# A change to a kernel

A Trainium2 kernel in raw Bass. Each change is traced through the code before it is run; then its result is given, and at the end why.

## The inputs

From the reference program:

~~~python
D_MODEL = 1024
BATCH = 1
SEQ = 256
DEPTH = 2
GRID_W = 64
CTX_LEN = 256
M_HEADS = 4
M_DQK = 128
M_DV = 256
M_CHUNK = 64
M_QK = M_HEADS * M_DQK
M_V = M_HEADS * M_DV
M_GATES = 2 * 2 * M_HEADS
A_HEADS = 8
A_KV_HEADS = 2
A_GROUP = A_HEADS // A_KV_HEADS
A_HD = 128
A_Q = A_HEADS * A_HD
A_KV = A_KV_HEADS * A_HD
Q_BLOCK = 128
ROPE_THETA = 10000.0
C_WIDTH = D_MODEL
CONV_K = 3
D_FF = 4 * D_MODEL
N_MOD = 6
EPS = 1e-6
COL_SIZES = (M_QK, M_QK, M_V, M_V, M_GATES, A_Q, A_KV, A_KV, C_WIDTH, C_WIDTH, C_WIDTH, D_MODEL, D_MODEL, D_MODEL)
IN_COLS = sum(COL_SIZES)
kernel_name = 'hybrid_mlstm_gqa_shortconv_prefix_block'
_drawn_inputs = setup_inputs
def setup_inputs(seed: int = 0) -> dict:
    key = jax.random.key(seed)
    ks = jax.random.split(key, 24)
    nrm = jax.random.normal
    f32 = jnp.float32
    ib = 0.1 * nrm(ks[8], (DEPTH, 2, 1, M_HEADS), f32)
    fb = 3.0 + jnp.linspace(0.0, 3.0, M_HEADS, dtype=f32)[None, None, None, :] + 0.1 * nrm(ks[9], (DEPTH, 2, 1, M_HEADS), f32)
    return {
        'x': nrm(ks[0], (BATCH, SEQ, D_MODEL), f32),
        'c': nrm(ks[1], (BATCH, D_MODEL), f32),
        'ctx': nrm(ks[2], (BATCH, CTX_LEN, D_MODEL), f32),
        'c_ctx': nrm(ks[3], (D_MODEL,), f32),
        'w_ada': nrm(ks[4], (DEPTH, D_MODEL, N_MOD * D_MODEL), f32) * (0.5 * D_MODEL ** -0.5),
        'b_ada': 0.02 * nrm(ks[5], (DEPTH, N_MOD * D_MODEL), f32),
        'norm1': 1.0 + 0.05 * nrm(ks[6], (DEPTH, D_MODEL), f32),
        'norm2': 1.0 + 0.05 * nrm(ks[7], (DEPTH, D_MODEL), f32),
        'w_in': nrm(ks[10], (DEPTH, D_MODEL, IN_COLS), f32) * D_MODEL ** -0.5,
        'mlstm_gate_b': jnp.concatenate([ib, fb], axis=2),
        'mlstm_norm': 1.0 + 0.05 * nrm(ks[11], (DEPTH, M_V), f32),
        'q_norm': 1.0 + 0.05 * nrm(ks[12], (DEPTH, A_HD), f32),
        'k_norm': 1.0 + 0.05 * nrm(ks[13], (DEPTH, A_HD), f32),
        'conv_w': nrm(ks[14], (DEPTH, CONV_K, C_WIDTH), f32) * CONV_K ** -0.5,
        'w_proj_m': nrm(ks[15], (DEPTH, M_V, D_MODEL), f32) * M_V ** -0.5,
        'w_proj_a': nrm(ks[16], (DEPTH, A_Q, D_MODEL), f32) * A_Q ** -0.5,
        'w_proj_c': nrm(ks[17], (DEPTH, C_WIDTH, D_MODEL), f32) * C_WIDTH ** -0.5,
        'w_out': nrm(ks[18], (DEPTH, D_MODEL, D_MODEL), f32) * D_MODEL ** -0.5,
        'w_up': nrm(ks[19], (DEPTH, D_MODEL, D_FF), f32) * D_MODEL ** -0.5,
        'w_down': nrm(ks[20], (DEPTH, D_FF, D_MODEL), f32) * D_FF ** -0.5,
        'final_norm': 1.0 + 0.05 * nrm(ks[21], (D_MODEL,), f32),
    }
def setup_inputs(seed=0):
    import zlib
    import numpy as np
    out = dict(_drawn_inputs(seed))
    spreads = {}
    factors = {'mlstm_norm': 8.0, 'q_norm': 8.0, 'k_norm': 8.0}
    for name, (base, spread) in spreads.items():
        noise = np.random.default_rng([zlib.crc32(name.encode()), seed]).standard_normal(out[name].shape)
        drawn = base * np.exp(spread * noise) if base else spread * noise
        out[name] = __import__('jax').numpy.asarray(drawn.astype(out[name].dtype))
    for name, factor in factors.items():
        out[name] = (out[name] * factor).astype(out[name].dtype)
    return out
~~~

## The kernel

This version passes the check below. Parts that the changes do not touch are left out, as marked.

~~~python
from contextlib import ExitStack
import numpy as np
import concourse.bass as bass
from concourse import mybir
F32 = mybir.dt.float32
F32R = mybir.dt.float32r
ALU = mybir.AluOpType
ACT = mybir.ActivationFunctionType
AX = mybir.AxisListType.X
P = 128
D = 1024
KT = D // P
DEPTH = 2
CTX = 256
LAT = 256
TOK = CTX + LAT
TT = TOK // P
GRID_W = 64
MH, MQK, MV = 4, 128, 256
AH, AKV, AHD = 8, 2, 128
CONV_K = 3
FF = 4 * D
PC = 256
NB = PC // P
NC = D // PC
EPS = 1e-6
ROPE_THETA = 10000.0
RAW = 3
# ... lines 29 to 34 left out
ROW_ADA, ROW_N1, ROW_N2, ROW_MN, ROW_CONV, ROW_QN, ROW_KN = 0, 48, 56, 64, 72, 96, 97
ROWS = 98
BACK = [1, 0, 3, 2]
def make_constants():
    ident = np.eye(P, dtype=np.float32)
    rot = np.zeros((P, P), np.float32)
# ... lines 41 to 50 left out
    ang = (pos[d // 64][:, :] * inv[d % 32][:, None]).astype(np.float32)
    sel = np.zeros((P, 4, 8), np.float32)
    for g in range(2):
# ... lines 54 to 61 stand in the diff
    elif s < CTX // P:
        out = [(0, P * (s + 1)), (CTX, TOK)]
# ... lines 64 to 71 left out
    at, res = 0, []
# ... lines 73 to 80 left out
def make_plan():
    plan = []
    def panel(kind, l, c, b=0):
        plan.append(dict(k="panel", kind=kind, l=l, c=c, b=b))
    def step(k, l, **kw):
        plan.append(dict(k=k, l=l, **kw))
# ... lines 87 to 117 stand in the diff
                step("qrot", l, j=j - 3)
            if 2 <= j <= 6:
                step("qbc", l, j=j - 2)
            if 1 <= j <= 5:
                step("qss", l, j=j - 1)
        seq = [("gate", c // 2, 0) if c % 2 == 0 else ("proj", c // 2, 0) for c in range(2, 8)]
# ... lines 124 to 139 stand in the diff
                step("probs", l, h=i - 1)
            if i < AH:
# ... lines 142 to 144 left out
        for c in range(NC):
            if c:
                panel("gate", l, c, 1)
            panel("proj", l, c, 1)
        for c in range(NC):
# ... lines 150 to 157 stand in the diff
                for j in range(NC - 1):
                    step("msplit", l, j=j)
            panel("proj", l, c, 2)
# ... lines 161 to 177 stand in the diff
    for st in plan:
# ... lines 179 to 187 stand in the diff
        uses[bank] += 1
    start = dict(k="start", l=0, u={})
    for name in range(3):
        use(start, f"par{name}", name)
    for kt in range(KT):
# ... lines 193 to 205 stand in the diff
            use(st, "f", 3)
        elif k == "gate_cols":
# ... lines 208 to 214 left out
        elif k == "value":
            for tt in range(TT) if st["l"] < DEPTH - 1 else range(CTX // P, TT):
                for d in range(2):
                    use(st, (tt, d), (2 * tt + d) % 4)
# ... lines 219 to 224 stand in the diff
            use(st, 0, 0)
# ... lines 226 to 228 left out
        elif k in ("scores", "probs"):
# ... lines 230 to 237 left out
PLAN, NPANELS, NSPLIT = make_plan()
PANELS = [st for st in PLAN if st["k"] == "panel"]
def panel_no(kind, l, c, b=0):
    return next(st["p"] for st in PANELS if (st["kind"], st["l"], st["c"], st["b"]) == (kind, l, c, b))
def trunk(nc, x, c, ctx_in, c_ctx, w_ada, b_ada, norm1, norm2, w_in, gate_b, mnorm, qnorm, knorm, conv_w,
          w_pm, w_pa, w_pc, w_out, w_up, w_down, fnorm, consts, out):
    ctx = ExitStack()
    with ctx:
        place = {}
        base = (nc.sbuf_base + 63) // 64 * 64
        def at(name, shape, dt, offset):
            return nc.alloc_sbuf_tensor_at(name, shape, dt, offset=base + offset)
        K16 = KT * TOK * 4
        o = 0
        xT = at("xT", [P, KT, TOK], F32, o); o += K16
        hH = at("hH", [P, KT, TOK], F32R, o); o += K16
        hL = at("hL", [P, KT, TOK], F32R, o); o += K16
        raw = at("raw", [P, RAW, KT, PC], F32, o); o += RAW * KT * PC * 4
        wH = at("wH", [P, 2, KT, PC], F32R, o); o += 2 * KT * PC * 4
        wL = at("wL", [P, 2, KT, PC], F32R, o); o += 2 * KT * PC * 4
        Y = o
# ... lines 259 to 261 left out
        rows = {n: at(n, [16, TOK], F32, Y + i * TOK * 4) for i, n in enumerate(names)}
# ... lines 263 to 272 left out
        T = o
        vaug = at("vaug", [P, TT, MH, MV + 1], F32, T)
        EP = at("EP", [P, 2, EPW], F32, T + 16448)
# ... lines 276 to 313 stand in the diff
        gain = at("gain", [P, KT, 2], F32, o); o += 64
        amax = at("amax", [P, 4], F32, o); o += 32
# ... lines 316 to 324 stand in the diff
            return ctx.enter_context(nc.semaphore(name))
# ... lines 326 to 328 left out
        s_raw = [sem(f"raw_loaded{i}") for i in range(RAW)]
        s_out = sem("out_stored")
        wH_ready = sem("weights_high_ready")
        wL_ready = sem("weights_rest_ready")
        panel_done = sem("panel_done")
        slot_free = [sem(f"slot_free{i}") for i in range(2)]
        full = [sem(f"bank_full{i}") for i in range(4)]
        free = [sem(f"bank_free{i}") for i in range(4)]
        s_const = sem("constants_ready")
        s_silu = sem("silu_ready")
        s_cexp = sem("c_exp_ready")
        s_xt = sem("x_turned")
        s_par = sem("params_ready")
# ... lines 342 to 347 stand in the diff
        ot_ready = sem("h_turned_scaled")
        wLv_ready = sem("weights_rest_vector_ready")
        sq_ready = sem("squares_ready")
        sq_used = sem("squares_used")
        hf_ready = sem("h_float_ready")
        hH_ready = sem("h_high_ready")
        h_ready = sem("h_ready")
# ... lines 355 to 357 left out
        wgH_ready = sem("gate_w_high_ready")
        wg_ready = sem("gate_w_ready")
        g_ready = sem("gates_tok_ready")
# ... lines 361 to 386 left out
        gate_exp = sem("gate_exp_ready")
# ... lines 388 to 397 left out
        def cols(l):
            return slice(0, TOK) if l < DEPTH - 1 else slice(CTX, TOK)
# ... lines 400 to 418 left out
        y_no, h_no = {}, {}
        n_y = n_h_ = n_x = 0
        x_no = {}
        for st in PLAN:
# ... lines 423 to 435 left out
            elif k == "panel" and st["kind"] in ("wo", "down"):
                x_no[l, st["kind"], st["b"], st["c"]] = n_x; n_x += 1
# ... lines 438 to 449 stand in the diff
                br = "mac"[b]
# ... lines 451 to 455 left out
            n = 2 if kind == "up" else 1
# ... lines 457 to 463 stand in the diff
            b, n = u
            eng.wait_ge(full[b], n + 1)
            return pc[:, b, :]
        n_fin = KT * 2 * DEPTH
# ... lines 468 to 476 stand in the diff
            sp.dma_start(con[:, :], consts).then_inc(s_small, 16)
# ... lines 478 to 489 left out
            for st in PLAN:
# ... lines 491 to 502 left out
                if st["k"] != "panel":
# ... lines 504 to 515 stand in the diff
                sp.wait_ge(f_ready, tt + 1)
                sp.dma_start(ov[:, tt, :], f_out[:, tt, :]).then_inc(s_out, 16)
            sp.wait_ge(s_out, 32)
        @block.tensor
        def _(pe):
            def claim(u):
                b, n = u
                if n:
                    pe.wait_ge(free[b], n)
                return pc[:, b, :]
            def filled(ins, u):
                ins.then_inc(full[u[0]], 1)
            def run_panel(st):
                p, kind, l = st["p"], st["kind"], st["l"]
# ... lines 530 to 548 stand in the diff
                    for tt in range(TT):
                        dst = pp[:, slot, tt // 2, (tt % 2) * PC:(tt % 2 + 1) * PC]
# ... lines 551 to 571 left out
            for st in PLAN:
# ... lines 573 to 575 left out
                elif k == "start":
# ... lines 577 to 582 left out
                    for kt in range(KT):
                        b = claim(u[f"x{kt}"])
# ... lines 585 to 627 stand in the diff
                    for name, g in (("i", 0), ("f", 1)):
# ... lines 629 to 759 left out
                elif k == "final":
                    for i in range(4):
                        b = claim(u[i])
                        pe.wait_ge(hf_ready, n_fin + 4 * (i % 2) + 4)
                        tt, half = i // 2, i % 2
# ... lines 765 to 769 left out
        def _(act):
            def split(st):
# ... lines 772 to 790 stand in the diff
                        split(nx)
                    kind, p, c_, b_ = st["kind"], st["p"], st["c"], st["b"]
                    slot = p % 2
# ... lines 794 to 844 left out
                    elif kind == "up":
                        act.wait_ge(panel_done, p + 1)
                        no = y_no[l, "up", b_, c_]
                        act.wait_ge(y_ready, no)
                        act.activation(y_tmp[:, :, ts_], src, ACT.Relu).then_inc(up_ready, 1)
# ... lines 850 to 874 stand in the diff
                    t0 = 0 if j == 0 else cols(l).start // P
                    act.activation(q_sd.rearrange("p (b t) -> p b t", b=NB)[:, :, t0:TT],
                                   b[:, 0:NB * TT].rearrange("p (b t) -> p b t", b=NB)[:, :, t0:TT],
                                   ACT.Sqrt, bias=eps).then_inc(qsd_ready, 1)
                elif k == "apply":
                    ts_ = slice(0, TOK) if not (l == DEPTH - 1 and st["n"] == 2) else cols(l)
                    if st["n"] == 2:
                        act.wait_ge(panel_done, panel_no("wo", l, NC - 1) + 1)
                    elif l:
                        act.wait_ge(panel_done, panel_no("up", l - 1, NC - 1, 3) + 1)
                    for kt in range(KT):
# ... lines 886 to 900 stand in the diff
                    h = st["h"]
# ... lines 902 to 905 left out
                    for d in range(2):
                        b = bank(act, u[f"m{d}"])
                        for s, row in enumerate(packed(l, d)):
                            for a, e, off in row:
                                last = act.activation(EP[:, d, off:off + e - a], b[:, a:e], ACT.Exp, scale=-1.0,
                                                      bias=g_col[:, d, s, d * MH + h:d * MH + h + 1])
# ... lines 912 to 961 left out
                elif k == "msplit":
                    j = st["j"]
                    act.wait_ge(m_ready, (l * 3 + 2) * NC + j + 1)
                    act.wait_ge(panel_done, panel_no("gate", l, NC - 1, 2) + 1)
                    act.activation(hH[:, 2 * j:2 * j + 2, cols(l)], merged[:, 2 * j:2 * j + 2, cols(l)],
# ... lines 967 to 972 stand in the diff
            def split(st):
                p, s = st["p"], st["s"]
                pool.wait_ge(wH_ready, s + 1)
                pool.tensor_tensor(wL[:, s % 2, 0:KP, :], raw[:, p % RAW, 0:KP, :], wH[:, s % 2, 0:KP, :].bitcast(F32),
                                   ALU.subtract).then_inc(wL_ready, 1)
# ... lines 978 to 988 stand in the diff
                    kind, c_, b_ = st["kind"], st["c"], st["b"]
# ... lines 990 to 998 left out
                    elif kind == "cc" and c_ == 0:
# ... lines 1000 to 1002 left out
                        pool.memset(c_u[:, :, :, LAT + 1:LAT + 2], 0.0).then_inc(cpad, 1)
                    elif kind == "cb":
                        y_rest(y_no[l, "c", c_], y_tmp[:, :, ts_], slice(2 * c_, 2 * c_ + 2), ts_)
                    elif kind == "up":
# ... lines 1007 to 1019 stand in the diff
                        pool.memset(rows["ones"][0:8, :], 1.0).then_inc(orow, 1)
                elif k == "weigh":
                    h = st["h"]
                    pool.wait_ge(P_ready, l * MH + h + 1)
# ... lines 1024 to 1045 left out
        def _(dve):
            count = [0]
            def link(ins):
                count[0] += 1
                ins.then_inc(dchain, 1)
                dve.wait_ge(dchain, count[0])
            def start_link(ins):
                count[0] += 1
                ins.then_inc(dchain, 1)
            def freed(ins, u):
                ins.then_inc(free[u[0]], 1)
            def split(st):
                p, s = st["p"], st["s"]
                dve.wait_ge(wH_ready, s + 1)
                dve.tensor_tensor(wL[:, s % 2, KP:KT, :], raw[:, p % RAW, KP:KT, :], wH[:, s % 2, KP:KT, :].bitcast(F32),
                                  ALU.subtract).then_inc(wLv_ready, 1)
            n_norm = 0
            for st in PLAN:
                k, l, u = st["k"], st["l"], st["u"]
                if k == "start":
# ... lines 1066 to 1076 left out
                    dve.tensor_copy(c2[:, :, 1], pars[2][:, 8:16]).then_inc(s_par, 1)
                    dve.wait_ge(s_par, 2)
                    dve.sem_inc(s_par, 1)
                    dve.wait_ge(s_cexp, 1)
# ... lines 1081 to 1086 stand in the diff
                    for kt in range(KT - 4, KT):
                        dve.wait_ge(free[u[f"x{kt}"][0]], u[f"x{kt}"][1] + 1)
                    dve.sem_inc(s_xt, KT)
                elif k == "panel":
# ... lines 1091 to 1094 left out
                    slot = p % 2
                    ts_ = cols(l)
# ... lines 1097 to 1111 stand in the diff
                        done = mv_ready if kind == "mv" else av_ready
                        dve.tensor_copy(dst, pp[:, slot, :, :].rearrange("p b (t n) -> p (b t) n", t=2)).then_inc(done, 1)
                        dve.wait_ge(done, MH * l + c_ + 1 if kind == "mv" else l + 1)
                        dve.sem_inc(slot_free[slot], 1)
                    elif kind == "proj":
                        dve.wait_ge(panel_done, p + 1)
                        dst = merged[:, 2 * c_:2 * c_ + 2, ts_] if b_ == 0 else gs[:, :, ts_]
# ... lines 1119 to 1165 left out
                    elif kind in ("wo", "down"):
# ... lines 1167 to 1176 left out
                                    start_link(i)
                        i.then_inc(x_ready, 1)
# ... lines 1179 to 1192 stand in the diff
                    ts_ = slice(0, TOK) if full_ else cols(l)
# ... lines 1194 to 1199 left out
                    for kt in range(KT):
                        link(dve.tensor_tensor(n_t[:, kt % 2, ts_], xT[:, kt, ts_], n_r[:, ts_], ALU.mult))
                        if kt >= 4:
                            dve.wait_ge(h_ready, h_no[l, n] + kt - 3)
                        for hs, v in hv:
                            i = dve.tensor_scalar(n_h[:, kt % 4, hs], n_t[:, kt % 2, hs], gain[:, kt, v:v + 1],
                                                  modT[:, l, sh + kt, v:v + 1], ALU.mult, ALU.add)
# ... lines 1207 to 1219 stand in the diff
                    dve.sem_inc(free[u["g"][0]], 1)
                    dve.tensor_copy(rows["g_back"][:, 0:CTX], rows["g_rows"][:, CTX - 1::-1]).then_inc(gr_ready, 1)
                    dve.tensor_copy(rows["g_back"][:, CTX:TOK], rows["g_rows"][:, TOK - 1:CTX - 1:-1]).then_inc(gr_ready, 1)
                elif k == "gate_sel":
                    R = {n: t[0:8, :] for n, t in rows.items()}
                    dve.wait_ge(s_wg, 80 * (l + 1))
                    b = bank(dve, u["f"])
                    freed(dve.tensor_scalar(R["f_pre"], b[0:8, :], gb[0:8, 1:2], None, ALU.add), u["f"])
# ... lines 1228 to 1233 stand in the diff
                    dve.wait_ge(orow, l + 1)
                    link(dve.tensor_tensor_scan(R["F_run"], R["ones"], R["log_f"], 0.0, ALU.mult, ALU.add))
# ... lines 1236 to 1243 left out
                    for nm, fr in (("M_back", "M_run"), ("a_back", "a_run")):
# ... lines 1245 to 1247 left out
                            start_link(i)
# ... lines 1249 to 1254 stand in the diff
                elif k == "gate_cols":
# ... lines 1256 to 1375 left out
                elif k == "probs":
# ... lines 1377 to 1383 left out
                    dve.sem_inc(pT_ready, 1)
                elif k == "final":
                    ts_ = cols(DEPTH)
                    for kt in range(KT):
# ... lines 1388 to 1395 stand in the diff
                        if i % 2 == 0:
                            start_link(j)
                            dve.wait_ge(dchain, count[0])
# ... lines 1399 to 1412 left out
def kernel(**inputs):
# ... lines 1414 to 1419 left out
    for name in _INS:
        a = _np.ascontiguousarray(inputs[name])
        arrays[f"in_{name}"] = a
        args.append(nc.dram_tensor(f"in_{name}", a.shape, _mybir.dt.from_np(a.dtype), kind="ExternalInput").ap())
    arrays["constants"] = make_constants()
    args.append(nc.dram_tensor("constants", (P, CONST_COLS), F32, kind="ExternalInput").ap())
    args.append(nc.dram_tensor("out", (1, LAT, D), F32, kind="ExternalOutput").ap())
    trunk(nc, *args)
    return _run(nc, [arrays], core_ids=[0]).results[0]["out"]
~~~

## The check

Each version is built for the chip and then run in the instruction-level simulator with its race detector on. The run must end, and the outputs must be finite and agree with the reference within bounds. A version can fail by a data race, a semaphore race, a deadlock, NaN or inf, wrong values, a read of memory that it has not written, or a refusal by the build. The simulator fills memory that was never written with NaN and refuses most reads of bytes that still belong to an earlier tile. The race detector takes semaphore waits and drains, with what follows from them, as order. Queue order serves between TensorE's matmuls and transposes, except in the row-tile case below; on another engine it does not order a compute instruction's write after an earlier compute instruction's read, whatever the distance. It also counts as data races, when nothing orders them, two engines on one PSUM bank and 32-partition quadrant, reads included; two matmuls from different row tiles of one tiling mode into one bank and quadrant; and two Pool instructions in which different Q7 cores both read or both write the same 16 partitions, the cores being counted from each operand's start partition. A wait on an engine's compute instruction covers its earlier compute instructions. Most reads of SBUF or PSUM bytes last written under another tensor's name are refused, padding included.

## Change 1, to the kernel above

~~~diff
--- before.py
+++ after.py
@@ -54,8 +54,10 @@
         for dr in range(2):
             for h in range(MH):
                 sel[dr * 8 + g * 4 + h, g * 2 + dr, dr * 4 + h] = 1.0
-    return np.concatenate([ident, rot, np.cos(ang), np.sin(ang), sel.reshape(P, 32)], axis=1).astype(np.float32)
-CONST_COLS = P + P + LAT + LAT + 32
+    add = np.zeros((P, 2), np.float32)
+    add[[0, 2], 0] = add[[1, 3], 1] = 1.0
+    return np.concatenate([ident, rot, np.cos(ang), np.sin(ang), sel.reshape(P, 32), add], axis=1).astype(np.float32)
+CONST_COLS = P + P + LAT + LAT + 32 + 2
 def spans(l, d, s):
     if d == 0:
         out = [(P * s, TOK)]
@@ -87,31 +89,49 @@
     def ada(l, a, b):
         for c in range(a, b):
             panel("ada", l, c)
-    ada(0, 0, 8)
+            if c % NC == NC - 1:
+                owed.append((l, c // NC))
+    def settle():
+        while owed:
+            l, m = owed.pop(0)
+            step("adaturn", l, m=m)
+    owed = []
     for l in range(DEPTH):
         more = l < DEPTH - 1
-        step("ss", l, n=1)
-        if l:
-            ada(l, 4, 8)
-        step("spread", l, n=1)
+        if l == 0:
+            for j in range(NC):
+                step("squares", l, n=1, j=j)
+            ada(0, 0, 8)
+        else:
+            ada(l, 3, 8)
+        settle()
         step("apply", l, n=1)
         step("gate_tok", l)
         panel("mk", l, 0)
-        step("gate_rows", l)
+        step("gate_sel", l)
         panel("mk", l, 1)
-        step("gate_sel", l)
+        step("gate_exp", l)
         panel("mq", l, 0)
+        step("gate_scan", l)
         panel("mq", l, 1)
+        step("gate_e", l)
+        panel("mv", l, 0)
+        step("gate_e2", l)
+        panel("mv", l, 1)
         step("gate_cols", l)
-        for h in range(MH):
-            panel("mv", l, h)
+        panel("mv", l, 2)
+        panel("mv", l, 3)
         for h in range(MH):
             step("weigh", l, h=h)
             panel("mo", l, h)
             ada(l, 8 + h, 9 + h)
+            if h:
+                step("turn", l, h=h - 1)
             step("value", l, h=h)
-            step("turn", l, h=h)
-        stream = [("ak", 0), ("aq", 0), ("aq", 1), ("aq", 2), ("aq", 3), ("av", 0), ("gate", 0), ("proj", 0)]
+        panel("av", l, 0)
+        settle()
+        step("turn", l, h=MH - 1)
+        stream = [("ak", 0), ("aq", 0), ("aq", 1), ("aq", 2), ("aq", 3), ("gate", 0), ("proj", 0)]
         for j, (kind, c) in enumerate(stream):
             panel(kind, l, c)
             if j >= 3:
@@ -124,16 +144,20 @@
         for i in range(AH + 2):
             if i < 6:
                 panel(seq[i][0], l, seq[i][1], 0)
-                ada(l, 12 + i, 13 + i)
+                settle()
+                if i == 0:
+                    step("qrot", l, j=4)
+                if i % 2:
+                    ada(l, 12 + i // 2, 13 + i // 2)
             elif i == 6:
-                ada(l, 18, 19)
                 panel("gate", l, 0, 1)
             elif i == 7:
-                ada(l, 19, 20)
-                if more:
-                    ada(l + 1, 0, 1)
-            elif more:
-                ada(l + 1, i - 7, i - 6)
+                ada(l, 15, 17)
+                settle()
+            elif i == 8:
+                ada(l, 17, 18)
+            elif i == 9:
+                ada(l, 18, 19)
             if i >= 2:
                 step("attend", l, h=i - 2)
             if 1 <= i <= AH:
@@ -150,8 +174,8 @@
             panel("cc", l, c)
             panel("cu", l, c)
             panel("cb", l, c)
-            if more and c == 0:
-                ada(l + 1, 3, 4)
+            if more and c < 3:
+                ada(l + 1, c, c + 1)
         for c in range(NC):
             panel("gate", l, c, 2)
             if c == NC - 1:
@@ -161,17 +185,20 @@
         step("msplit", l, j=NC - 1)
         for c in range(NC):
             panel("wo", l, c)
-        step("ss", l, n=2)
-        ada(l, 20, 24)
-        step("spread", l, n=2)
+            if c:
+                step("squares", l, n=2, j=c - 1)
+        step("squares", l, n=2, j=NC - 1)
+        ada(l, 19, 24)
+        settle()
         step("apply", l, n=2)
         for g in range(FF // D):
             for c in range(NC):
                 panel("up", l, c, g)
             for c in range(NC):
                 panel("down", l, c, g)
-    step("ss", DEPTH, n=1)
-    step("spread", DEPTH, n=1)
+                if g == FF // D - 1 and c:
+                    step("squares", l + 1, n=1, j=c - 1)
+        step("squares", l + 1, n=1, j=NC - 1)
     step("final", DEPTH)
     p = s = 0
     uses = [0, 0, 0, 0]
@@ -179,9 +206,8 @@
         if st["k"] == "panel":
             st["p"] = p
             p += 1
-            if st["kind"] != "ada":
-                st["s"] = s
-                s += 1
+            st["s"] = s
+            s += 1
         st["u"] = {}
     def use(st, name, bank):
         st["u"][name] = (bank, uses[bank])
@@ -193,13 +219,14 @@
         use(start, f"x{kt}", kt % 4)
     for st in plan:
         k = st["k"]
-        if k == "ss":
+        if k == "squares" and st["j"] == 0:
             use(st, "ss", 3)
-        elif k == "spread":
-            use(st, "r", 2)
+            norm_use = st["u"]
+        elif k == "squares":
+            st["u"] = norm_use
+        elif k == "adaturn":
+            use(st, 0, 2)
         elif k == "gate_tok":
-            use(st, "g", 0)
-        elif k == "gate_rows":
             use(st, "g", 1)
         elif k == "gate_sel":
             use(st, "i", 2)
@@ -219,6 +246,8 @@
         elif k == "turn":
             use(st, 0, 0)
             use(st, 1, 1)
+        elif k == "gate_scan":
+            st["u"] = next(q for q in plan if q["k"] == "gate_sel" and q["l"] == st["l"])["u"]
         elif k == "qss":
             use(st, 0, 3)
         elif k == "qbc":
@@ -276,38 +305,40 @@
         sig_o = at("sig_o", [P, 2, NB, TOK], F32, T + 26688)
         y_tmp = at("y_tmp", [P, NB, TOK], F32, T + 34944)
         junk = at("junk", [P, MV], F32, T + 39040)
-        g_tok = at("g_tok", [P, TT, 16], F32, T + 40064)
         g_col = at("g_col", [P, 4, TT, 8], F32, T + 40320)
         mstat = at("mstat", [P, TT, 6], F32, T + 40832)
         mss = at("mss", [P, TT], F32, T + 40960)
         mrs = at("mrs", [P, TT], F32, T + 41024)
         w_gate = at("w_gate", [P, KT, 16], F32, T + 41088)
-        wgH = at("wgH", [P, KT, 16], F32R, T + 41600)
-        wgL = at("wgL", [P, KT, 16], F32R, T + 42112)
-        gb = at("gb", [8, 2], F32, T + 42624)
+        wgH = at("wgH", [P, KT, P], F32R, T + 26688)
+        wgL = at("wgL", [P, KT, P], F32R, T + 30784)
+        gb = at("gb", [8, 2], F32, T + 41600)
         v_a = at("v_a", [P, TT, PC], F32, T)
         k_a = at("k_a", [P, NB, TOK], F32, T + 4096)
         q_a = at("q_a", [P, AH, TOK], F32, T + 8192)
         pr = at("pr", [P, 6 * 256], F32, T + 24576)
         prT = at("prT", [P, 6 * 256], F32, T + 30720)
         q_sq = at("q_sq", [P, NB, TOK], F32, T + 30720)
-        q_t = at("q_t", [P, NB, LAT], F32, T + 40960)
+        q_t = at("q_t", [P, NB, LAT], F32, T + 36864)
         c_sb = at("c_sb", [P, NB, TOK], F32, T)
         c_u = at("c_u", [P, NB, 2, LAT + 2], F32, T + 4096)
         c_acc = at("c_acc", [P, NB, 2, LAT], F32, T + 8256)
-        n_sq = at("n_sq", [P, 2, TOK], F32, T)
-        n_t = at("n_t", [P, 2, TOK], F32, T + 6144)
-        n_h = at("n_h", [P, 4, TOK], F32, T + 10240)
-        f_out = at("f_out", [P, 2, D], F32, T + 20480)
+        n_sq = at("n_sq", [P, 2, 2, TOK], F32, T)
+        n_r = at("n_r", [P, TOK], F32, T + 8192)
+        n_t = at("n_t", [P, 2, TOK], F32, T + 10240)
+        n_h = at("n_h", [P, 4, TOK], F32, T + 14336)
+        f_out = at("f_out", [P, 2, D], F32, T + 22528)
         par_rows = [at(f"par_rows{i}", [P, P], F32, T + 30720 + 512 * i) for i in range(3)]
-        o = T + 43008
+        o = T + 41664
         gs = at("gs", [P, NB, TOK], F32, o); o += NB * TOK * 4
         con = at("con", [P, CONST_COLS], F32, o); o += (CONST_COLS * 4 + 31) // 32 * 32
         small = at("small", [P, 32], F32, o); o += 128
         mean_d, mean_h, eps = small[:, 0:1], small[:, 1:2], small[:, 2:3]
-        n_sd, n_rs = small[:, 4:8], small[:, 8:12]
         q_sd, q_rs = small[:, 16:24], small[:, 24:32]
-        pars = [at(f"pars{i}", [P, P], F32, o + 512 * i) for i in range(3)]; o += 1536
+        pars = [at(f"pars{i}", [P, P if i < 2 else 24], F32, o + 512 * i) for i in range(3)]; o += 1120
+        ada_rows = at("ada_rows", [4, D], F32, o); o += 4 * D
+        c_win = at("c_win", [P, KT * 4 + P], F32R, o); o += 640
+        cHL = c_win[:, 0:KT * 4].rearrange("p (k n) -> p k n", n=4)
         modT = at("modT", [P, 2, 48, 2], F32, o); o += 768
         c2 = at("c2", [P, KT, 2], F32, o); o += 64
         c2e = at("c2e", [P, KT, 2], F32, o); o += 64
@@ -316,9 +347,10 @@
         anb = at("anb", [P, 4], F32, o); o += 32
         asum = at("asum", [P, 4], F32, o); o += 32
         ars = at("ars", [P, 4], F32, o); o += 32
+        pairs = con[:, CONST_COLS - 2:CONST_COLS]
         ident, rot = con[:, 0:P], con[:, P:2 * P]
         ropeC, ropeS = con[:, 2 * P:2 * P + LAT], con[:, 2 * P + LAT:2 * P + 2 * LAT]
-        sel = con[:, 2 * P + 2 * LAT:CONST_COLS].rearrange("p (g m) -> p g m", g=4)
+        sel = con[:, 2 * P + 2 * LAT:CONST_COLS - 2].rearrange("p (g m) -> p g m", g=4)
         pp = ctx.enter_context(nc.psum_tensor("pp", [P, 2, NB, TOK], F32))
         pc = ctx.enter_context(nc.psum_tensor("pc", [P, 4, TOK], F32))
         def sem(name):
@@ -342,6 +374,11 @@
         x_ready = sem("x_pair_ready")
         sd_ready = sem("deviation_ready")
         rs_ready = sem("reciprocal_ready")
+        ada_copied = sem("ada_rows_copied")
+        mod_ready = sem("modulation_ready")
+        s_cz = sem("c_window_zeroed")
+        cH_ready = sem("c_high_ready")
+        wgz_ready = sem("gate_w_zeroed")
         qsd_ready = sem("q_deviation_ready")
         qrs_ready = sem("q_reciprocal_ready")
         mrs_ready = sem("h_deviation_ready")
@@ -438,12 +475,10 @@
         taken = [no for key, no in sorted(y_no.items(), key=lambda kv: kv[1]) if key[1] != "a"]
         yf_of = {no: i for i, no in enumerate(taken)}
         def x_needed(st):
-            l, n = st["l"], st["n"]
-            if l == 0 and n == 1:
-                return 0
+            l, n, j = st["l"], st["n"], st["j"]
             if n == 2:
-                return x_no[l, "wo", 0, NC - 1] + 1
-            return x_no[l - 1, "down", FF // D - 1, NC - 1] + 1
+                return x_no[l, "wo", 0, j] + 1
+            return x_no[l - 1, "down", FF // D - 1, j] + 1
         def operand(st):
             kind, l, c, b = st["kind"], st["l"], st["c"], st["b"]
             if kind == "proj":
@@ -457,7 +492,7 @@
             return hH, hL, h_ready, lambda kt: h_no[l, n] + kt + 1
         def next_panel(st):
             p = st["p"] + 1
-            return PANELS[p] if p < NPANELS and "s" in PANELS[p] else None
+            return PANELS[p] if p < NPANELS else None
         def raw_arrived(eng, p):
             eng.wait_ge(s_raw[p % RAW], 16 * (p // RAW + 1))
         def bank(eng, u, what=None):
@@ -468,9 +503,9 @@
         dchain = sem("vector_chain")
         def spans_tt(l):
             return list(range(TT)) if l < DEPTH - 1 else list(range(CTX // P, TT))
-        def norm_tiles(st):
+        def norm_cols(st):
             only_latent = st["l"] == DEPTH or (st["l"] == DEPTH - 1 and st["n"] == 2)
-            return range(CTX // P, TT) if only_latent else range(TT)
+            return slice(CTX, TOK) if only_latent else slice(0, TOK)
         block = ctx.enter_context(nc.Block())
         @block.sync
         def _(sp):
@@ -504,12 +539,8 @@
                     continue
                 p = st["p"]
                 if p >= RAW:
-                    old = PANELS[p - RAW]
-                    if "s" in old:
-                        sp.wait_ge(wL_ready, old["s"] + 1)
-                        sp.wait_ge(wLv_ready, old["s"] + 1)
-                    else:
-                        sp.wait_ge(panel_done, old["p"] + 1)
+                    sp.wait_ge(wL_ready, p - RAW + 1)
+                    sp.wait_ge(wLv_ready, p - RAW + 1)
                 sp.dma_start(raw[:, p % RAW, :, :], panel_source(st)).then_inc(s_raw[p % RAW], 16)
             ov = out[0].rearrange("(t p) d -> p t d", p=P)
             for tt in range(2):
@@ -530,19 +561,19 @@
                 slot = p % 2
                 if p >= 2:
                     pe.wait_ge(slot_free[slot], p // 2)
-                if kind == "ada":
-                    raw_arrived(pe, p)
-                    if p == 0:
-                        pe.wait_ge(s_silu, 1)
-                    for b in range(NB):
-                        for kt in range(KT):
-                            last = pe.matmul(pp[:, slot, b, 0:2], raw[:, p % RAW, kt, b * P:(b + 1) * P], c2[:, kt, :],
-                                             start=kt == 0, stop=kt == KT - 1)
-                    last.then_inc(panel_done, 1)
-                    return
                 ws = st["s"] % 2
                 pe.wait_ge(wL_ready, st["s"] + 1)
                 pe.wait_ge(wLv_ready, st["s"] + 1)
+                if kind == "ada":
+                    if p == 0:
+                        pe.wait_ge(s_silu, 2)
+                    for kt in range(KT):
+                        four = c_win[:, 4 * kt:4 * kt + P]
+                        for part in (wH, wL):
+                            last = pe.matmul(pp[:, slot, 0, 0:PC], four, part[:, ws, kt, :],
+                                             start=kt == 0 and part is wH, stop=kt == KT - 1 and part is wL)
+                    last.then_inc(panel_done, 1)
+                    return
                 hi, lo, ready, need = operand(st)
                 if kind in ("mv", "av"):
                     pe.wait_ge(ready, need(KT - 1))
@@ -585,43 +616,36 @@
                         for tt in range(TT):
                             last = pe.transpose(b[:, tt * P:(tt + 1) * P], x_in[:, tt, kt * P:(kt + 1) * P], ident)
                         filled(last, u[f"x{kt}"])
-                elif k == "ss":
-                    b = claim(u["ss"])
-                    if n_norm == 0:
+                elif k == "squares":
+                    j = st["j"]
+                    b = claim(u["ss"]) if j == 0 else pc[:, u["ss"][0], :]
+                    if n_norm == 0 and j == 0:
                         pe.wait_ge(s_const, 3)
-                    for kt in range(KT):
-                        pe.wait_ge(sq_ready, n_norm * KT + kt + 1)
-                        tts = norm_tiles(st)
-                        for tt in tts:
-                            last = pe.matmul(b[:, tt:tt + 1], n_sq[:, kt % 2, tt * P:(tt + 1) * P], mean_d,
-                                             start=kt == 0 and tt == tts[0], stop=kt == KT - 1, skip_group_check=True)
-                        if kt < KT - 1:
-                            last.then_inc(sq_used, 1)
-                    filled(last, u["ss"])
-                    n_norm += 1
-                elif k == "spread":
-                    b = claim(u["r"])
-                    pe.wait_ge(rs_ready, n_norm)
-                    for tt in norm_tiles(st):
-                        last = pe.matmul(b[:, tt * P:(tt + 1) * P], n_rs[:, tt:tt + 1].to_broadcast([P, P]), ident,
+                    pe.wait_ge(sq_ready, n_norm * NC + j + 1)
+                    ts_ = norm_cols(st)
+                    for i in range(2):
+                        last = pe.matmul(b[:, ts_], mean_d.to_broadcast([P, P]), n_sq[:, j % 2, i, ts_],
+                                         start=j == 0 and i == 0, stop=j == NC - 1 and i == 1)
+                    if j < NC - 1:
+                        last.then_inc(sq_used, 1)
+                    else:
+                        filled(last, u["ss"])
+                        n_norm += 1
+                elif k == "adaturn":
+                    b = claim(u[0])
+                    pe.wait_ge(ada_copied, 6 * NC * l + NC * (st["m"] + 1))
+                    for i in range(KT):
+                        last = pe.matmul(b[:, 2 * i:2 * i + 2], ada_rows[:, i * P:(i + 1) * P], pairs[0:4, :],
                                          start=True, stop=True)
-                    filled(last, u["r"])
+                    filled(last, u[0])
                 elif k == "gate_tok":
                     b = claim(u["g"])
                     pe.wait_ge(wg_ready, l + 1)
-                    pe.wait_ge(h_ready, h_no[l, 1] + KT)
-                    for tt in range(TT):
-                        for kt in range(KT):
-                            dst, hs = b[:, tt * 16:(tt + 1) * 16], slice(tt * P, (tt + 1) * P)
-                            pe.matmul(dst, hH[:, kt, hs], wgH[:, kt, :], start=kt == 0, stop=False)
-                            pe.matmul(dst, hH[:, kt, hs], wgL[:, kt, :], start=False, stop=False)
-                            last = pe.matmul(dst, hL[:, kt, hs], wgH[:, kt, :], start=False, stop=kt == KT - 1)
-                    filled(last, u["g"])
-                elif k == "gate_rows":
-                    b = claim(u["g"])
-                    pe.wait_ge(g_ready, l + 1)
-                    for tt in range(TT):
-                        last = pe.transpose(b[0:16, tt * P:(tt + 1) * P], g_tok[:, tt, :], ident)
+                    for kt in range(KT):
+                        pe.wait_ge(h_ready, h_no[l, 1] + kt + 1)
+                        pe.matmul(b[:, :], wgH[:, kt, :], hH[:, kt, :], start=kt == 0, stop=False)
+                        pe.matmul(b[:, :], wgH[:, kt, :], hL[:, kt, :], start=False, stop=False)
+                        last = pe.matmul(b[:, :], wgL[:, kt, :], hH[:, kt, :], start=False, stop=kt == KT - 1)
                     filled(last, u["g"])
                 elif k == "gate_sel":
                     pe.wait_ge(gr_ready, 3 * l + 3)
@@ -772,19 +796,21 @@
                 p, s = st["p"], st["s"]
                 raw_arrived(act, p)
                 if s >= 2:
-                    act.wait_ge(panel_done, [q["p"] for q in PANELS if q.get("s") == s - 2][0] + 1)
+                    act.wait_ge(panel_done, p - 1)
                 act.activation(wH[:, s % 2, :, :], raw[:, p % RAW, :, :], ACT.Copy).then_inc(wH_ready, 1)
             def y_high(no, src, kts, ts_):
                 act.wait_ge(yf_ready, yf_of[no] + 1)
                 act.activation(yH[:, kts, ts_], src, ACT.Copy).then_inc(yH_ready, 1)
-            n_norm = n_hf = n_m = 0
-            if "s" in PANELS[0]:
-                split(PANELS[0])
+            n_norm = n_hf = 0
             for st in PLAN:
                 k, l, u = st["k"], st["l"], st["u"]
                 if k == "start":
                     act.wait_ge(s_par, 3)
                     act.activation(c2e[:, :, :], c2[:, :, :], ACT.Exp, scale=-1.0).then_inc(s_cexp, 1)
+                    act.wait_ge(s_silu, 1)
+                    act.wait_ge(s_cz, 1)
+                    act.activation(cHL[:, :, 0:2], c2[:, :, :], ACT.Copy).then_inc(cH_ready, 1)
+                    split(PANELS[0])
                 elif k == "panel":
                     nx = next_panel(st)
                     if nx:
@@ -850,25 +876,21 @@
                         act.wait_ge(up_ready, (l * 4 + b_) * NC + c_ + 1)
                         act.sem_inc(slot_free[slot], 1)
                         y_high(no, y_tmp[:, :, ts_], slice(2 * c_, 2 * c_ + 2), ts_)
-                elif k == "ss":
-                    need = x_needed(st)
-                    if need == 0:
+                elif k == "squares":
+                    j, ts_ = st["j"], norm_cols(st)
+                    if l == 0 and st["n"] == 1:
                         act.wait_ge(s_xt, KT)
                     else:
-                        act.wait_ge(x_ready, need)
-                    ts_ = slice(0, TOK) if l < DEPTH and not (l == DEPTH - 1 and st["n"] == 2) else cols(DEPTH)
-                    for kt in range(KT):
-                        if kt >= 2:
-                            act.wait_ge(sq_used, n_norm * (KT - 1) + kt - 1)
-                        elif n_norm:
-                            act.wait_ge(sq_used, n_norm * (KT - 1))
-                        act.activation(n_sq[:, kt % 2, ts_], xT[:, kt, ts_], ACT.Square).then_inc(sq_ready, 1)
-                    n_norm += 1
-                    b = bank(act, u["ss"])
-                    t0 = norm_tiles(st)[0]
-                    if n_norm == 1:
-                        act.wait_ge(s_const, 3)
-                    act.activation(n_sd[:, t0:TT], b[:, t0:TT], ACT.Sqrt, bias=eps).then_inc(sd_ready, 1)
+                        act.wait_ge(x_ready, x_needed(st))
+                    if n_norm or j >= 2:
+                        act.wait_ge(sq_used, n_norm * (NC - 1) + max(j - 1, 0))
+                    act.activation(n_sq[:, j % 2, :, ts_], xT[:, 2 * j:2 * j + 2, ts_], ACT.Square).then_inc(sq_ready, 1)
+                    if j == NC - 1:
+                        n_norm += 1
+                        b = bank(act, u["ss"])
+                        if n_norm == 1:
+                            act.wait_ge(s_const, 3)
+                        act.activation(n_r[:, ts_], b[:, ts_], ACT.Sqrt, bias=eps).then_inc(sd_ready, 1)
                 elif k == "qss":
                     j = st["j"]
                     b = bank(act, u[0])
@@ -886,15 +908,16 @@
                         act.wait_ge(hf_ready, n_hf + 1)
                         act.activation(hH[:, kt, ts_], n_h[:, kt % 4, ts_], ACT.Copy).then_inc(hH_ready, 1)
                         n_hf += 1
-                    n_m += KT
                     if st["n"] == 1:
                         act.wait_ge(s_wg, 80 * (l + 1))
-                        act.activation(wgH[:, :, :], w_gate[:, :, :], ACT.Copy).then_inc(wgH_ready, 1)
-                elif k == "gate_sel":
+                        act.wait_ge(wgz_ready, 2 * l + 2)
+                        act.activation(wgH[:, :, 0:16], w_gate[:, :, :], ACT.Copy).then_inc(wgH_ready, 1)
+                elif k == "gate_exp":
                     act.wait_ge(fneg_ready, l + 1)
                     act.activation(rows["f_exp"][0:8, :], rows["f_neg"][0:8, :], ACT.Exp).then_inc(fln_ready, 1)
                     act.wait_ge(fln_ready, 2 * l + 1)
                     act.activation(rows["f_exp"][0:8, :], rows["f_exp"][0:8, :], ACT.Ln, bias=1.0).then_inc(fln_ready, 1)
+                elif k == "gate_e":
                     act.wait_ge(erow_ready, l + 1)
                     act.activation(rows["e_run"][0:8, :], rows["e_run"][0:8, :], ACT.Exp).then_inc(eexp_ready, 1)
                 elif k == "weigh":
@@ -967,6 +990,7 @@
                                    ACT.Copy).then_inc(hH_ready, 1)
         @block.gpsimd
         def _(pool):
+            pool.memset(c_win[:, :].bitcast(F32), 0.0).then_inc(s_cz, 1)
             pool.memset(mean_d, 1.0 / D).then_inc(s_const, 1)
             pool.memset(mean_h, 1.0 / AHD).then_inc(s_const, 1)
             pool.memset(eps, EPS).then_inc(s_const, 1)
@@ -978,11 +1002,11 @@
             def y_rest(no, src, kts, ts_):
                 pool.wait_ge(yH_ready, no + 1)
                 pool.tensor_tensor(yL[:, kts, ts_], src, yH[:, kts, ts_].bitcast(F32), ALU.subtract).then_inc(y_ready, 1)
-            n_hH = 0
-            n_chain = 0
             for st in PLAN:
                 k, l, u = st["k"], st["l"], st["u"]
-                if k == "panel":
+                if k == "start":
+                    split(PANELS[0])
+                elif k == "panel":
                     nx = next_panel(st)
                     if nx:
                         split(nx)
@@ -1007,13 +1031,20 @@
                         y_rest(y_no[l, "up", b_, c_], y_tmp[:, :, ts_], slice(2 * c_, 2 * c_ + 2), ts_)
                 elif k == "apply":
                     ts_ = slice(0, TOK) if not (l == DEPTH - 1 and st["n"] == 2) else cols(l)
+                    if st["n"] == 1:
+                        if l:
+                            pool.wait_ge(panel_done, panel_no("down", l - 1, NC - 1, FF // D - 1) + 1)
+                        else:
+                            pool.wait_ge(s_par, 3)
+                        for t in (wgH, wgL):
+                            pool.memset(t[:, :, :].bitcast(F32), 0.0).then_inc(wgz_ready, 1)
                     for kt in range(KT):
                         pool.wait_ge(hH_ready, h_no[l, st["n"]] + kt + 1)
                         pool.tensor_tensor(hL[:, kt, ts_], n_h[:, kt % 4, ts_], hH[:, kt, ts_].bitcast(F32),
                                            ALU.subtract).then_inc(h_ready, 1)
                     if st["n"] == 1:
                         pool.wait_ge(wgH_ready, l + 1)
-                        pool.tensor_tensor(wgL[:, :, :], w_gate[:, :, :], wgH[:, :, :].bitcast(F32),
+                        pool.tensor_tensor(wgL[:, :, 0:16], w_gate[:, :, :], wgH[:, :, 0:16].bitcast(F32),
                                            ALU.subtract).then_inc(wg_ready, 1)
                         pool.wait_ge(h_ready, h_no[l, 1] + KT)
                         pool.memset(vaug[:, :, :, MV:MV + 1], 1.0).then_inc(vones, 1)
@@ -1081,6 +1112,10 @@
                     link(dve.tensor_scalar(c2e[:, :, :], c2e[:, :, :], 1.0, None, ALU.add))
                     link(dve.reciprocal(c2e[:, :, :], c2e[:, :, :]))
                     dve.tensor_tensor(c2[:, :, :], c2[:, :, :], c2e[:, :, :], ALU.mult).then_inc(s_silu, 1)
+                    dve.wait_ge(cH_ready, 1)
+                    dve.tensor_tensor(cHL[:, :, 2:4], c2[:, :, :], cHL[:, :, 0:2].bitcast(F32),
+                                      ALU.subtract).then_inc(s_silu, 1)
+                    split(PANELS[0])
                     for kt in range(KT):
                         b = bank(dve, u[f"x{kt}"])
                         freed(dve.tensor_copy(xT[:, kt, :], b[:, :]), u[f"x{kt}"])
@@ -1097,15 +1132,12 @@
                     src = pp[:, slot, :, ts_]
                     if kind == "ada":
                         dve.wait_ge(panel_done, p + 1)
-                        half = dict(scalar2=0.5, op1=ALU.mult) if 8 <= c_ < 12 else dict(scalar2=None)
-                        start_link(dve.tensor_scalar(out=modT[:, l, 2 * c_, :], in0=pp[:, slot, 0, 0:2],
-                                                     scalar1=pars[l][:, ROW_ADA + 2 * c_:ROW_ADA + 2 * c_ + 1],
-                                                     op0=ALU.add, **half))
-                        dve.tensor_scalar(out=modT[:, l, 2 * c_ + 1, :], in0=pp[:, slot, 1, 0:2],
-                                          scalar1=pars[l][:, ROW_ADA + 2 * c_ + 1:ROW_ADA + 2 * c_ + 2],
-                                          op0=ALU.add, **half).then_inc(slot_free[slot], 1)
-                        dve.wait_ge(dchain, count[0])
-                        dve.wait_ge(slot_free[slot], p // 2 + 1)
+                        i = c_ % NC
+                        if i == 0 and l + c_:
+                            dve.wait_ge(mod_ready, 6 * l + c_ // NC)
+                        dve.tensor_copy(ada_rows[:, i * PC:(i + 1) * PC], pp[0:4, slot, 0, 0:PC]).then_inc(ada_copied, 1)
+                        dve.wait_ge(ada_copied, 6 * NC * l + c_ + 1)
+                        dve.sem_inc(slot_free[slot], 1)
                     elif kind in ("mv", "av"):
                         dve.wait_ge(panel_done, p + 1)
                         dst = vaug[:, :, c_, 0:MV] if kind == "mv" else v_a[:, :, :]
@@ -1179,14 +1211,24 @@
                         dve.wait_ge(dchain, count[0])
                         dve.wait_ge(x_ready, n + 1)
                         dve.sem_inc(slot_free[slot], 1)
-                elif k == "ss":
-                    t0 = norm_tiles(st)[0]
-                    n_norm += 1
-                    dve.wait_ge(sd_ready, n_norm)
-                    dve.sem_inc(free[u["ss"][0]], 1)
-                    dve.reciprocal(n_rs[:, t0:TT], n_sd[:, t0:TT]).then_inc(rs_ready, 1)
-                elif k == "spread":
-                    n_r, u_r = bank(dve, u["r"]), u["r"]
+                elif k == "adaturn":
+                    m = st["m"]
+                    b = bank(dve, u[0])
+                    dst = modT[:, l, KT * m:KT * (m + 1), :]
+                    bias = pars[l][:, ROW_ADA + KT * m:ROW_ADA + KT * (m + 1)].unsqueeze(2).to_broadcast([P, KT, 2])
+                    freed(dve.tensor_tensor(dst, b[:, 0:2 * KT].rearrange("p (k v) -> p k v", v=2), bias, ALU.add), u[0])
+                    dve.wait_ge(free[u[0][0]], u[0][1] + 1)
+                    if m == 2:
+                        dve.tensor_scalar(dst, dst, 0.5, None, ALU.mult).then_inc(mod_ready, 1)
+                    else:
+                        dve.sem_inc(mod_ready, 1)
+                elif k == "squares":
+                    if st["j"] == NC - 1:
+                        n_norm += 1
+                        ts_ = norm_cols(st)
+                        dve.wait_ge(sd_ready, n_norm)
+                        dve.sem_inc(free[u["ss"][0]], 1)
+                        link(dve.reciprocal(n_r[:, ts_], n_r[:, ts_]))
                 elif k == "apply":
                     n = st["n"]
                     full_ = not (l == DEPTH - 1 and n == 2)
@@ -1207,13 +1249,7 @@
                             if (hs, v) != hv[-1]:
                                 start_link(i)
                         i.then_inc(hf_ready, 1)
-                    dve.sem_inc(free[u_r[0]], 1)
                 elif k == "gate_tok":
-                    b = bank(dve, u["g"])
-                    dve.tensor_copy(g_tok[:, :, :], b[:, 0:TT * 16].rearrange("p (t n) -> p t n", t=TT)).then_inc(g_ready, 1)
-                    dve.wait_ge(g_ready, l + 1)
-                    dve.sem_inc(free[u["g"][0]], 1)
-                elif k == "gate_rows":
                     b = bank(dve, u["g"])
                     dve.tensor_copy(rows["g_rows"][:, :], b[0:16, :]).then_inc(gr_ready, 1)
                     dve.wait_ge(gr_ready, 3 * l + 1)
@@ -1228,6 +1264,8 @@
                     dve.wait_ge(free[u["f"][0]], u["f"][1] + 1)
                     dve.scalar_tensor_tensor(out=R["f_neg"], in0=R["f_pre"], scalar=-1.0, in1=R["f_pre"],
                                              op0=ALU.mult, op1=ALU.min).then_inc(fneg_ready, 1)
+                elif k == "gate_scan":
+                    R = {n: t[0:8, :] for n, t in rows.items()}
                     dve.wait_ge(fln_ready, 2 * l + 2)
                     link(dve.scalar_tensor_tensor(out=R["log_f"], in0=R["f_pre"], scalar=0.0, in1=R["f_exp"],
                                                   op0=ALU.min, op1=ALU.subtract))
@@ -1249,6 +1287,8 @@
                         else:
                             i.then_inc(cols_in, 1)
                     dve.wait_ge(dchain, count[0])
+                elif k == "gate_e2":
+                    R = {n: t[0:8, :] for n, t in rows.items()}
                     dve.wait_ge(eexp_ready, l + 1)
                     dve.tensor_copy(R["e_back"][:, 0:CTX], R["e_run"][:, CTX - 1::-1]).then_inc(cols_in, 1)
                     dve.tensor_copy(R["e_back"][:, CTX:TOK], R["e_run"][:, TOK - 1:CTX - 1:-1]).then_inc(cols_in, 1)
@@ -1388,8 +1428,6 @@
                         dve.scalar_tensor_tensor(out=xT[:, kt, ts_], in0=xT[:, kt, ts_],
                                                  scalar=pars[2][:, 16 + kt:17 + kt], in1=n_r[:, ts_],
                                                  op0=ALU.mult, op1=ALU.mult).then_inc(hf_ready, 1)
-                    dve.wait_ge(hf_ready, n_fin + KT)
-                    dve.sem_inc(free[u_r[0]], 1)
                     for i in range(4):
                         b = bank(dve, u[i])
                         j = dve.tensor_copy(f_out[:, i // 2, (i % 2) * 512:(i % 2 + 1) * 512], b[:, :])
~~~

### Trace

1. Hunks in order.
 - Constants: `add` columns, `CONST_COLS` + 2, read as `pairs`.
 - Plan: `owed`/`settle`, steps `squares`, `adaturn`, `gate_exp`, `gate_scan`, `gate_e`, `gate_e2`; ada panels move and gain an `s` number.
 - Banks: `squares` bank 3, `adaturn` bank 2, `gate_tok` bank 1; `gate_scan` borrows `gate_sel`'s uses.
 - SBUF: `wgH`/`wgL` widen to 128 columns at T+26688 and T+30784; `n_sq`, `n_r`, `n_t`, `n_h`, `f_out`, `q_t` move; T region ends at 41664; `ada_rows`, `c_win` new; `pars[2]` narrows to 24.
 - Semaphores: `ada_copied`, `mod_ready`, `s_cz`, `cH_ready`, `wgz_ready`.
 - SP, TensorE, ScalarE, Pool, VectorE bodies for those steps.

2. Order of ada against its consumers. For l=0, `ada(0,0,8)` owes m=0,1, and `settle` precedes `apply` n=1. In the head loop `ada(l,8+h,9+h)` gives c=8..11, so m=2 is owed and settled after `av`. In the attention loop, i=1,3,5 give c=12,13,14; i=7 gives 15,16 and settles m=3; 17 and 18 follow, then `ada(l,19,24)` owes m=4,5 (c=19 and 23). For l=1, c=0,1,2 come in the conv loop and `ada(l,3,8)` supplies 3..7. Every column 0..23 is made once.

3. Is `ada_rows` overwritten before its turn reads it? At c=4 of l=0, i=0 and `mod_ready` must reach 1. `owed` holds m=0 while panels 4..7 are emitted, but `adaturn` m=0 comes only in the later `settle()`. VectorE at panel c=4 reaches `if i == 0 and l + c_: dve.wait_ge(mod_ready, 6 * l + c_ // NC)` with value 1. But is NC 4?

4. `NC = D // PC` = 1024/256 = 4. A group m is therefore 4 panels of 256, 1024 columns, 6 groups and 24 panels, so `c // NC` = 1 at c=4. `mod_ready` is raised only on VectorE in the `adaturn` branch: `.then_inc(mod_ready, 1)` for m=2, else `dve.sem_inc(mod_ready, 1)`. VectorE walks PLAN in order in `for st in PLAN`. The emission for l=0 is `ada(0,0,8)` and then `settle()`. Inside `ada` the only effect beside `panel` is `owed.append`.

5. Could anything place `adaturn` m=0 between panels 3 and 4? `step("adaturn", ...)` appears only in `settle`, and `settle` is called after `ada(0, 0, 8)` returns. In the printed plan VectorE thus waits at panel c=4 for `mod_ready >= 1`, whose only increment is a later instruction of its own stream. Does the wait compare with something smaller? l + c_ = 4, nonzero; 6·0 + 4//4 = 1; `mod_ready` is 0. The wait cannot be met.

6. Is the `settle` text exact? `def settle(): while owed: l, m = owed.pop(0); step("adaturn", l, m=m)`, and `ada` ends with `if c % NC == NC - 1: owed.append((l, c // NC))`. The diff's context lines `for c in range(a, b): panel("ada", l, c)` stand directly above that append, with no other statement. Might left-out lines reorder the plan? Lines 161 to 205 are all printed, in the kernel or in the diff: after the loops come `p = s = 0` and `uses`, then numbering. No sort is printed, and lines 73 to 80 precede `make_plan`. The definition of `panel` only appends.

7. Does the same pattern recur? For l=1, `ada(l,3,8)` emits c=3 (owes m=0), then c=4, whose wait is 6+1=7 while only six l=0 turns could have been made: the same shape. `ada(l,19,24)` emits c=19, owes m=4, then c=20 waits for 5 (l=0) with m=4 unsettled: the same again. By contrast c=8 waits for 2 after both turns, and c=12 waits for 3 after the settle that follows `av`: those would be met.

8. What happens before that wait? The start step: `c_win` is zeroed by Pool (`s_cz`), ScalarE writes `cHL[:, :, 0:2]`, VectorE writes 2:4, and `s_silu` reaches 2. TensorE's `if p == 0: pe.wait_ge(s_silu, 2)` covers the first use. The window `c_win[:, 4*kt:4*kt+P]` for kt=7 ends at 28+128=156, inside 160. Rows 0..3 of the product are c high and low parts, so `ada_rows` takes partitions 0:4, and `pairs[0:4,:]` adds 0+2 and 1+3: sound.

9. Does the start deadlock earlier? Panel 0's split: ScalarE's `split(PANELS[0])` follows `cH_ready`; VectorE's follows its own `s_silu` increment; Pool's is in `start`. At panel p the engines split p+1: for s=2, `panel_done >= p-1` with p=2 means panel 0 is done. This advances. VectorE copies panels 0 to 3 into `ada_rows`, each with `ada_copied` then `slot_free`. At panel 4 VectorE may first split panel 5, then waits for ever. TensorE then needs `slot_free` for panel 6 and stops; SP stops on `wLv_ready`.

10. Squares, briefly: `sq_used` at j=2 waits for 1, at j=3 for 2, and for the next norm's j=0 for 3, j=1 for 3; two `n_sq` buffers match. ScalarE's `squares` at l=0 waits for `s_xt`, which VectorE raises in `start`; VectorE's `sd_ready` at j=3 needs TensorE's four groups, all before the ada panels. The reciprocal is chained. No stop arises here ahead of panel 4.

11. Gate operands: `wgH` as stationary with 128 columns, `b[:, :]` 512 fp32, one bank; columns past 16 are zeroed by Pool and `wgz_ready` holds ScalarE back. This lies beyond the stop and cannot be met first. `gate_scan` shares `u` with `gate_sel`, no second claim is made for it in the printed lines.

12. Forecast: the wait on `mod_ready` at ada panel 4 of layer 0 needs an increment that the same VectorE stream issues only after panel 7, on every schedule. Nothing printed before it fails with certainty, as steps 8 to 10 show. The run should stop there, as a deadlock.

Verdict before the run: it deadlocks (chance of passing: 4 in 100).

### Result

The version deadlocked.

~~~text
DeadlockException: Deadlock detected!
simulate(): machine quiescent with 27 timeline(s) still parked — deadlock:
  core 0 I-1015: parked on SemWait { wait: SyncWait { sync_type: semaphore, id: 110, ant_name: Some("slot_free0"), wait_mode: sem_ge_imm, wait_value: Some(3), wait_reg: None }, receive_overhead_ns: 12 }
  core 0 I-13979: parked on SemWait { wait: SyncWait { sync_type: semaphore, id: 109, ant_name: Some("panel_done"), wait_mode: sem_ge_imm, wait_value: Some(7), wait_reg: None }, receive_overhead_ns: 8 }
  core 0 I-15812: parked on SemWait { wait: SyncWait { sync_type: semaphore, id: 107, ant_name: Some("weights_high_ready"), wait_mode: sem_ge_imm, wait_value: Some(9), wait_reg: None }, receive_overhead_ns: 35 }
[cut]
~~~

## Trying a fix

Step 5's fault: `slot_free0` ≥ 3 lacks panel 4's release; `panel_done` ≥ 7 and `weights_high_ready` ≥ 9 follow. VectorE's line is cut. Column 16 repeats it. Worse, layer 1's columns 0..2 precede layer 0's 19..23, breaking `ada_rows` and counts. Turns must precede reuse, columns run in order.

~~~diff
--- before.py
+++ after.py
@@ -89,4 +89,6 @@
     def ada(l, a, b):
         for c in range(a, b):
+            if c % NC == 0:
+                settle()
             panel("ada", l, c)
             if c % NC == NC - 1:
@@ -104,5 +106,5 @@
             ada(0, 0, 8)
         else:
-            ada(l, 3, 8)
+            ada(l, 0, 8)
         settle()
         step("apply", l, n=1)
@@ -175,6 +177,6 @@
             panel("cu", l, c)
             panel("cb", l, c)
-            if more and c < 3:
-                ada(l + 1, c, c + 1)
+            if c < 3:
+                ada(l, 19 + c, 20 + c)
         for c in range(NC):
             panel("gate", l, c, 2)
@@ -189,5 +191,5 @@
                 step("squares", l, n=2, j=c - 1)
         step("squares", l, n=2, j=NC - 1)
-        ada(l, 19, 24)
+        ada(l, 22, 24)
         settle()
         step("apply", l, n=2)
~~~

Each group's `adaturn` now precedes the next group's first panel, and columns run 0..23 within layer 0, then layer 1, so `mod_ready` and `ada_copied` match their formulas. Bank 2's use numbers follow the new plan. The new risk is a turn inside the attention and conv loops; larger is a hidden fault in the moved gate steps or in the T region beyond `n_sq` and `n_r`, most of which the early stop never exercised. Chance of passing: 66 in 100.

The patched version passed the check.

The run confirms the cure in the simulator (not run on a chip): turns now precede the waits that they satisfy. No hunk was tested alone. Of the risk named before the run, only the turn in the conv loop is new: change 1 already settled m=3 at i=7 of the attention loop. Layer 1's columns 0..2 did not break `ada_rows`: the wait for 6 would stop VectorE before that write. The patch gives up making those columns during layer 0's conv loop, yet keeps that slot for columns 19..21. For the wait at c=4, `settle()` after `owed.append` would also serve (not run).

## Why change 1 failed

The rule comes from the code: VectorE walks PLAN in order and alone raises `mod_ready`, so each turn must stand before the panel that waits for it. Before the change no ada panel waited for a turn: VectorE wrote each panel's own columns of `modT` straight from its PSUM slot. A chip would hang too (not run): the Trainium skill's page on debugging hangs names unsatisfiable semaphore waits as a cause.

The trace in hindsight. Steps 4 and 5 decided it, and they hold. Step 9's stop of TensorE at panel 6 is borne out by the message.

Step 1 is wrong in a detail that does not bear on the verdict: `n_sq` does not move, it stays at T and doubles in size. `n_r` does not move either: it is a new SBUF tensor where a PSUM bank served before.

Step 2 counts the columns rightly but does not ask whether layer 1's first three may stand before layer 0's last five. Step 7's list is incomplete: it lacks c=16, and layer 1's c=0, which waits for 6 with four turns made.

Step 9's "may first split panel 5" rests on left-out lines in VectorE's panel branch. The first run stopped before the gate steps of step 11; the patched version went through them and passed.

To carry over. When a panel waits for a step on the same in-order engine to release a buffer, list the plan in emission order and check that each wait's releasing step stands before it, across every call and layer.
